# A change to a kernel

A Trainium2 kernel in Tile. Each change is traced through the code before it is run; then its result is given, and at the end why.

## The inputs

From the reference program:

~~~python
D_MODEL = 1024
BATCH = 1
SEQ = 1024
DEPTH = 1
DA_HEADS = 4
DA_QK_DIM = 64
DA_V_DIM = 2 * DA_QK_DIM
DA_QK_WIDTH = DA_HEADS * 2 * DA_QK_DIM
DA_WIDTH = DA_HEADS * DA_V_DIM
DN_HEADS = 4
DN_K_DIM = 128
DN_V_DIM = 128
DN_WIDTH = DN_HEADS * DN_V_DIM
DN_QKV_WIDTH = DN_HEADS * (2 * DN_K_DIM + DN_V_DIM)
CONV_WIDTH = 4
CHUNK = 64
MIX_WIDTH = DA_WIDTH + DN_WIDTH
D_FF = 4 * D_MODEL
Q_BLOCK = 128
EPS = 1e-6
IN_WIDTH = 2 * DA_QK_WIDTH + DA_WIDTH + DN_QKV_WIDTH + DN_WIDTH + 2 * DN_HEADS
SPLIT_1 = DA_QK_WIDTH
SPLIT_2 = SPLIT_1 + DA_QK_WIDTH
SPLIT_3 = SPLIT_2 + DA_WIDTH
SPLIT_4 = SPLIT_3 + DN_QKV_WIDTH
SPLIT_5 = SPLIT_4 + DN_WIDTH
SPLIT_6 = SPLIT_5 + DN_HEADS
kernel_name = "hymba_diffattn_gdn_sqrelu"
_drawn_inputs = setup_inputs
def setup_inputs(seed: int = 0) -> dict:
    key = jax.random.key(seed)
    ks = jax.random.split(key, 20)
    f32 = jnp.float32
    nrm = lambda k, shape, s: jax.random.normal(k, shape, f32) * s
    dt = jnp.exp(jax.random.uniform(ks[12], (DEPTH, DN_HEADS), f32, math.log(1e-3), math.log(1e-1)))
    return {
        "x": jax.random.normal(ks[0], (BATCH, SEQ, D_MODEL), f32),
        "norm1_w": 1.0 + nrm(ks[1], (DEPTH, D_MODEL), 0.02),
        "w_in": nrm(ks[2], (DEPTH, D_MODEL, IN_WIDTH), D_MODEL ** -0.5),
        "lambda_q1": nrm(ks[3], (DEPTH, DA_QK_DIM), 0.1),
        "lambda_k1": nrm(ks[4], (DEPTH, DA_QK_DIM), 0.1),
        "lambda_q2": nrm(ks[5], (DEPTH, DA_QK_DIM), 0.1),
        "lambda_k2": nrm(ks[6], (DEPTH, DA_QK_DIM), 0.1),
        "q_norm_w": 1.0 + nrm(ks[7], (DEPTH, DA_QK_DIM), 0.02),
        "k_norm_w": 1.0 + nrm(ks[8], (DEPTH, DA_QK_DIM), 0.02),
        "da_out_norm_w": 1.0 + nrm(ks[9], (DEPTH, DA_V_DIM), 0.02),
        "conv_w": nrm(ks[10], (DEPTH, CONV_WIDTH, DN_QKV_WIDTH), CONV_WIDTH ** -0.5),
        "A_log": jnp.log(jax.random.uniform(ks[11], (DEPTH, DN_HEADS), f32, 1.0, 16.0)),
        "dt_bias": dt + jnp.log(-jnp.expm1(-dt)),
        "dn_out_norm_w": 1.0 + nrm(ks[13], (DEPTH, DN_V_DIM), 0.02),
        "w_out": nrm(ks[14], (DEPTH, MIX_WIDTH, D_MODEL), MIX_WIDTH ** -0.5),
        "norm2_w": 1.0 + nrm(ks[15], (DEPTH, D_MODEL), 0.02),
        "w_up": nrm(ks[16], (DEPTH, D_MODEL, D_FF), D_MODEL ** -0.5),
        "w_down": nrm(ks[17], (DEPTH, D_FF, D_MODEL), D_FF ** -0.5),
    }
def setup_inputs(seed=0):
    import zlib
    import numpy as np
    out = dict(_drawn_inputs(seed))
    spreads = {}
    factors = {'lambda_q1': 4.156,
     'lambda_k1': 3.019,
     'lambda_q2': 8.0,
     'q_norm_w': 5.334,
     'k_norm_w': 5.876,
     'da_out_norm_w': 5.063,
     'dn_out_norm_w': 7.342,
     'norm2_w': 3.504}
    for name, (base, spread) in spreads.items():
        noise = np.random.default_rng([zlib.crc32(name.encode()), seed]).standard_normal(out[name].shape)
        drawn = base * np.exp(spread * noise) if base else spread * noise
        out[name] = __import__('jax').numpy.asarray(drawn.astype(out[name].dtype))
    for name, factor in factors.items():
        out[name] = (out[name] * factor).astype(out[name].dtype)
    return out
~~~

## The kernel

This version passes the check below. Parts that the changes do not touch are left out, as marked.

~~~python
import math
from contextlib import ExitStack
import concourse.bass as bass
import concourse.tile as tile
from concourse import mybir
from concourse.masks import make_identity
from concourse._compat import with_exitstack
F32 = mybir.dt.float32
F32R = mybir.dt.float32r
BF16 = mybir.dt.bfloat16
AF = mybir.ActivationFunctionType
ALU = mybir.AluOpType
AX = mybir.AxisListType
PSUM = bass.MemoryType.PSUM
DRAM = bass.MemoryType.DRAM
P = 128
SEQ = 1024
DM = 1024
KB = DM // P
NT = SEQ // P
HEADS = 4
DQK = 64
FF = 4096
# ... lines 24 to 30 stand in the diff
SCAN_START = 24000.0
AHEAD = 3
MODES = 270.0
SLACK = 300.0
PE_SLACK = 500.0
class Task:
    def __init__(self, prio, gen, group):
        self.prio, self.gen, self.group = prio, gen, group
        self.done, self.ready, self.want, self.issued = None, 0.0, None, None
class Interleave:
    HOP = 180.0
    def __init__(self, now):
        self.now = self.t = self.clock = now
        self.free = dict.fromkeys("SVGP", now)
        self.held, self.streams, self.tasks, self.count, self.open = {}, [], [], 0, {}
    def add(self, prio, gen, delay=0.0, res=None):
        self.streams.append([prio, self.count, gen, self.now + delay, res])
# ... lines 48 to 52 left out
    def task(self, prio, gen, group=None):
        self.count += 1
        x = Task((prio, self.count), gen, group)
        x.ready = self.t + self.HOP
        self.open[group] = self.open.get(group, 0) + 1
        self.tasks.append(x)
        self.go_on(x)
        return x
# ... lines 61 to 73 left out
    def starts(self):
        found = []
        for x in self.tasks:
# ... lines 77 to 79 left out
            else:
                t = self.at(x.want)
                if t is not None:
                    found.append((max(x.ready, t, self.clock), x, t))
        return found
    def step(self, to):
        while True:
# ... lines 87 to 92 left out
            if isinstance(x.want, tuple):
# ... lines 94 to 98 left out
                x.ready = max(x.ready, self.t + self.HOP)
# ... lines 100 to 105 left out
    def hold(self, res, until=1e12):
        self.held[res] = until
    def leave(self, res):
        self.held[res] = self.t + self.HOP
    def first(self, name):
        both = ("qsc", "rsc") if name == "sc" else [(name, i) for i in range(2)]
        return min(both, key=lambda x: self.held.get(x, 0.0))
    def bank(self, name, at=0.0):
        yield at, [name]
# ... lines 115 to 127 stand in the diff
        while self.streams or self.tasks:
            event = self.step(self.now)
            if event is None and not self.streams:
                break
            at = [self.at(x[3]) for x in self.streams]
            at = [1e12 if t is None else max(t, self.until(x[4])) for t, x in zip(at, self.streams)]
            i = next((i for m in (PE_SLACK, 0.0) for i, t in enumerate(at) if t <= self.now - m), None)
            if i is None:
                nxt = min([*at, 1e12 if event is None else event])
# ... lines 137 to 145 left out
def act(n, accum=False):
    return "S", 55.0 + 0.83 * n + (280.0 if accum else 0.0)
def vec(n, extra=0.0):
    return "V", 68.0 + 1.045 * n + extra
def powr(n):
    return "G", 400.0 + 158.0 * n
def load(latency=2500.0):
    return "P", 480.0, latency
STORE = "G", 590.0, 4200.0
def when(f):
    return lambda: -1e12 if f() else None
# ... lines 157 to 163 left out
):
    nc = tc.nc
    V, S, G, T = nc.vector, nc.scalar, nc.gpsimd, nc.tensor
# ... lines 167 to 171 left out
    dram = ctx.enter_context(tc.tile_pool(name="dram", bufs=1, space=DRAM))
    hpool = ctx.enter_context(tc.tile_pool(name="hpool", bufs=1))
    wctx = ctx.enter_context(ExitStack())
    wpool = wctx.enter_context(tc.tile_pool(name="wpool", bufs=1, side="right"))
# ... lines 176 to 184 left out
        pool, shape, dt, bufs = FORMS[tag]
# ... lines 186 to 190 left out
    for tag in ("wraw", "wL0", 0, 1, 2, "wL1", "padL", "wH0", "nss", "nr", "nrt", 3, "wH1", "padH"):
        if tag in FORMS:
            ahead[tag] = laid(tag)
        elif tag in range(4):
            smalls.append((wpool, whpool)[tag // 3].tile([P, 32], F32, name=f"small{tag}"))
        else:
            (wpool if tag == "padL" else whpool).tile([P, 8 if tag == "padL" else 80], F32, name=tag)
    zg_d = dram.tile([NT, P, 512], F32, name="zg_d")
    park_d = dram.tile([HEADS, NT, P, 5, P], F32, name="park_d")
    mixn_d = dram.tile([NT, P, 512], F32, name="mixn_d")
    mixa_d = dram.tile([NT, P, 256], F32, name="mixa_d")
# ... lines 202 to 208 stand in the diff
    ud = {i: dram.tile([FF // 512, P, 2, 512], F32, name=f"ud{i}") for i in range(1, 8)}
    hH = hpool.tile([P, KB, SEQ], F32R, name="hH")
    hL = hpool.tile([P, KB, SEQ], F32R, name="hL")
    def load_unit(src, k0=0, nk=KB):
        width = src.shape[-1]
        wh, wl = staged("wH"), staged("wL")
# ... lines 215 to 217 left out
        for k in range(0, nk, st):
            raw = laid("wraw")[:, :st * width].rearrange("p (k c) -> p k c", k=st)
            nc.sync.dma_start(raw, src[:, k0 + k:k0 + k + st, :])
            S.copy(wh[:, k:k + st, :], raw)
            V.tensor_tensor(wl[:, k:k + st, :], raw, wh[:, k:k + st, :].bitcast(F32), ALU.subtract)
# ... lines 223 to 228 left out
    def nat(ps, tb, w, c0, c1, k0=0, nk=KB):
# ... lines 230 to 244 left out
    def rstd(o, ss, scale, eps, pool, tag, n):
        t = pool.tile([P, n], F32, tag=tag, name=tag) if pool else laid(tag)
        V.tensor_scalar(t, ss, scale, eps, ALU.mult, ALU.add)
        G.tensor_tensor(o, t, neghalf[:, :n], ALU.pow)
# ... lines 249 to 263 left out
    pj = pctx.enter_context(tc.tile_pool(name="pj", bufs=2, space=PSUM))
    p1ctx = ctx.enter_context(ExitStack())
    ph = p1ctx.enter_context(tc.tile_pool(name="ph", bufs=2, space=PSUM, side="right"))
    pm = p1ctx.enter_context(tc.tile_pool(name="pm", bufs=2, space=PSUM, side="right"))
    pt_ = p1ctx.enter_context(tc.tile_pool(name="pt_", bufs=2, space=PSUM, side="right"))
    spctx = ExitStack()
    sp = spctx.enter_context(tc.tile_pool(name="sp", bufs=1, reuse_waits="tile"))
    gpctx = ExitStack()
    gp = gpctx.enter_context(tc.tile_pool(name="gp", bufs=1))
    n1ctx = ExitStack()
    n1 = n1ctx.enter_context(tc.tile_pool(name="n1", bufs=1, side="right"))
    ab = const.tile([P, NT, 8], F32, name="ab")
    def z_unit():
        ops = [staged(t).rearrange("p (k c) -> p k c", k=KB) for t in ("wH", "wL")]
        raws = []
        for k in range(0, KB, 2):
            raw = n1.tile([P, 2 * UC], F32, tag="wraw", name="wraw", bufs=8)
# ... lines 281 to 286 left out
    def load_xT(tb, parts=1):
# ... lines 288 to 317 left out
        ps = pool.tile([P, 512], F32, tag=tag, name="ps_z")
# ... lines 319 to 328 left out
        ps = pool.tile([P, 512], F32, tag=tag, name="ps_z")
# ... lines 330 to 334 left out
    def z_gate(tb, u, ps, raw=False):
# ... lines 336 to 359 left out
    def z_square(tb):
        ss = n1.tile([P, 1], F32, tag="nss", name="nss", bufs=4)
        S.activation(xts[tb], xts[tb], AF.Square, accum_out=ss)
# ... lines 363 to 368 left out
        S.activation(diags[tb], ident, AF.Copy, scale=roots[tb])
    def z_spread(tb):
        ps = pm.tile([P, 512], F32, tag="pm", name="ps_r")
# ... lines 372 to 406 left out
    with tc.manual_schedule(engines={T.engine, V.engine, S.engine, G.engine}):
# ... lines 408 to 436 left out
        parts = z_scale_parts(3)
# ... lines 438 to 443 left out
        pools = {3: (pj, "pj"), 4: (ph, "ph"), 5: (pt_, "pt"), 6: (pj, "pj"), 7: (ph, "ph")}
# ... lines 445 to 454 left out
        for tb in range(3, NT):
            for u in range(2):
                nxt, at = spread_at.get((tb, u), (None, 0))
                z[tb, u] = z_mm(tb, u, *pools[tb], nxt, at)
                if nxt is not None:
                    parts = z_scale_parts(nxt)
# ... lines 461 to 488 left out
    rows = gp.tile([50, P], F32, name="rows")
# ... lines 490 to 494 left out
    ps = ph.tile([P, 512], F32, tag="ph", name="ps_pv")
# ... lines 496 to 507 left out
    V.tensor_reduce(lams, lamp, axis=AX.X, op=ALU.add)
# ... lines 509 to 515 left out
    cidx = lambda h, c: 8 * h + c
    hc = lambda t: t.rearrange("p (h c) -> p h c", h=4)
    v4 = lambda t: t.rearrange("p (c d) -> p c d", d=P)
# ... lines 519 to 526 left out
    S.activation(hc(beta), bv, AF.Exp, scale=-1.0)
# ... lines 528 to 536 left out
    S.activation(e, au, AF.Exp, scale=-1.0)
# ... lines 538 to 555 left out
    ps = ph.tile([P, 512], F32, tag="ph", name="ps_g")
# ... lines 557 to 574 left out
    def ta(name, bufs, dt=F32):
        return sa.tile([P, 512], dt, tag=name, name=name, bufs=bufs)
    ssq, ssk, rq, bp, kds, vsc = smalls + [sp.tile([P, 32], F32, name=n) for n in ("kds", "vsc")]
# ... lines 578 to 626 left out
    def cols4(t, h, hf):
        return t[:, 8 * h + 4 * hf:8 * h + 4 * hf + 4]
# ... lines 629 to 632 left out
    def transposed(src):
        ps = pt_.tile([P, 512], F32, tag="pt", name="ps_t")
        for c in range(4):
            T.transpose(ps[:, c * P:(c + 1) * P], src[:, c * P:(c + 1) * P], ident)
        return ps
    def gram(l, r):
        ps = pm.tile([P, 512], F32, tag="pm", name="ps_m")
        for c in range(4):
            cs = slice(c * P, (c + 1) * P)
# ... lines 642 to 645 left out
        for hf in range(2):
# ... lines 647 to 672 left out
    for h, hf, y, th in skew(dn_proj(1)):
# ... lines 674 to 676 left out
        ps = transposed(k2)
        psm = gram(k2, k2)
        kn = ta("kn", 2)
# ... lines 680 to 690 left out
        for c in range(4):
            i = cidx(h, 4 * hf + c)
            cs = slice(c * P, (c + 1) * P)
# ... lines 694 to 707 left out
    def horner(hs, hf):
        pb, z = {}, {}
        for h in hs:
            gb = gbs[h]
            for b in range(4):
                bs = slice(32 * b, 32 * b + 32)
                p0 = 32 * h + 8 * b + 4 * hf
                nc.sync.dma_start(v4(gb[bs, :])[:, :, bs], fsg_d[p0:p0 + 4, :].rearrange("c (r k) -> r c k", k=32))
            z[h] = sp.tile([P, 512], F32, tag="lw", name="W", bufs=10)
            V.transpose(z[h], gb)
        for h in hs:
# ... lines 719 to 723 left out
            V.tensor_tensor(v4(pb[h])[:, :, 0:96], v4(ps)[:, :, 0:96], bc_mask(blk)[:, :, 0:96], ALU.mult)
        for m in (96, 64, 32):
            for h in hs:
# ... lines 727 to 730 left out
                zv, pv4 = v4(z[h])[0:m, :, P - m:P], v4(ps)[0:m, :, 0:m]
                if m == 96:
                    V.tensor_tensor(zv, zv, pv4, ALU.subtract)
                else:
                    S.activation(zv, pv4, AF.Copy, scale=-1.0)
        for h in hs:
            V.tensor_tensor(v4(z[h]), v4(z[h]), bc_col(cols4(vsc, h, hf)), ALU.mult)
            W[h, hf] = z[h]
    V.reciprocal(rvs, vsc)
    V.tensor_tensor(neg_eg, neg_eg, rvs, ALU.mult)
    inverse = invert()
    for h, hf, q2 in skew(dn_proj(0)):
# ... lines 743 to 755 stand in the diff
            cs = slice(c * P, (c + 1) * P)
            V.scalar_tensor_tensor(qk[:, cs], psm[:, cs], bp[:, i:i + 1], dts[h, hf][:, cs], ALU.mult, ALU.mult)
        park(h, hf, 4, qk)
        next(inverse, None)
    for _ in inverse:
        pass
    heads = [((h, h + 1), hf) for hf in range(2) for h in (0, 2)]
    for h, hf, v2 in skew(dn_proj(2)):
        vs = ta("kn", 2)
        V.transpose(vs, v2)
        put_blocks(park_d[h, 4 * hf:4 * hf + 4, :, 2, :].rearrange("c p d -> (c p) d"), vs)
        if hf == 0:
            horner(*heads.pop(0))
# ... lines 769 to 775 left out
    pB = s2ctx.enter_context(tc.tile_pool(name="pB", bufs=1, space=PSUM, **left))
# ... lines 777 to 783 left out
    sr = dctx.enter_context(tc.tile_pool(name="sr", bufs=1, **right))
    sdctx = ExitStack()
    sd = sdctx.enter_context(tc.tile_pool(name="sd", bufs=1, **right))
    px = qctx.enter_context(tc.tile_pool(name="px", bufs=1, space=PSUM, **right))
    scctx = ctx.enter_context(ExitStack())
    qsc = scctx.enter_context(tc.tile_pool(name="qsc", bufs=1, space=PSUM, **right))
    flow = Interleave(BEGIN)
    flow.free.update(BEFORE)
# ... lines 792 to 795 left out
    def bank_tile(pool, res, name):
        return pool.tile([P, 512], F32, tag=f"{res[0]}{res[1]}", name=name)
    state = dict(scan=False, proj=False, attn=False, free=False, out=False, o1=0, o2=0, gates=0, begun=0, units=0,
                 rows=0, started=0, popped=0, valued=0, first=False, op=0)
    pools, T_ops = {}, []
    tctx, tpctx = ExitStack(), ExitStack()
    HF = (slice(0, 64), slice(64, 128))
    TR = 110.0
    def fp32(n):
# ... lines 805 to 814 stand in the diff
    def plan(gate, srcs, make):
        job = dict(gate=gate, make=make, n=len(srcs), ready=[])
        jobs.append(job)
        pieces.extend(srcs)
        return job
    def plan_unit(gate, src, k0=0, nk=KB):
# ... lines 821 to 828 left out
    def weight_loads():
        for i, src in enumerate(pieces):
            yield when(lambda i=i: rounds[0] > i - 2)
            t = laid("wraw")[:, :512].rearrange("p (k c) -> p k c", k=src.shape[1])
            yield load(0.0)
            nc.sync.dma_start(t, src)
            landings.append((t, flow.t + 4500.0))
    def weight_rounds():
        i = 0
        for job in jobs:
            yield when(job["gate"])
            for hi, lo in job["make"](job):
                yield lambda i=i: landings[i][1] if len(landings) > i else None
                raw = landings[i][0]
                yield act(512, )
                S.copy(hi, raw)
                yield vec(512)
                V.tensor_tensor(lo, raw, hi.bitcast(F32), ALU.subtract)
                job["ready"].append(flow.t + flow.HOP)
                i += 1
                rounds[0] = i
    def scan():
# ... lines 851 to 862 left out
                rr[h] = sb.tile([P, P], F32, tag="sr", name="sr", bufs=4)
# ... lines 864 to 879 left out
        loads = flow.task(2, chunk_loads(0))
        for c in range(NT):
# ... lines 882 to 891 left out
            if c > 1:
                yield when(lambda: state["o2"] >= c - 1), None
            for h in range(HEADS):
# ... lines 895 to 898 left out
            if c + 1 < NT:
                loads = flow.task(2, chunk_loads(c + 1))
            yield t, None
            Sold = dict(St)
            for h in range(HEADS):
                yy[h] = y4[:, h * P:(h + 1) * P]
                if c < NT - 1:
                    T.matmul(PA[h], pk[:, h, 1, :], yy[h], start=True, stop=True)
            if c < NT - 1:
# ... lines 908 to 910 left out
            if c < NT - 1:
                yield t, None
    ends = {}
    def scan_out(c, Sold, yy):
        pkb, zg = {}, {}
        def chunk_loads():
            yield when(lambda: state["o2"] >= c)
            for h in range(HEADS):
                pkb[h] = sb.tile([P, 2, P], F32, tag="pkb", name="pkb", bufs=5)
                yield load(4800.0)
                nc.sync.dma_start(pkb[h], park_d[h, c, :, 3:5, :])
        def gate_load():
            yield when(lambda: state["gates"] >= c)
            zg[0] = sb.tile([P, 512], F32, tag="zgt", name="zgt", bufs=1)
# ... lines 925 to 931 stand in the diff
            for h in range(HEADS):
                T.matmul(o1[:, h * P:(h + 1) * P], pkb[h][:, 0, :], Sold[h], start=True, stop=True)
            flow.hold("pB")
            flow.pe(4 * fp32(P))
            def decayed():
                yield vec(512)
                V.tensor_tensor(v4(oc), v4(o1), bc_col(eg[:, c::8]), ALU.mult)
                flow.leave("pB")
            t = flow.task(1, decayed())
            state["o1"] += 1
            yield t, "pB"
        else:
            state["o1"] += 1
        o2 = pB.tile([P, 512], F32, tag="pB", name="ps_o2")
        for h in range(HEADS):
            T.matmul(o2[:, h * P:(h + 1) * P], pkb[h][:, 1, :], yy[h], start=True, stop=True)
        flow.hold("pB")
        flow.pe(4 * fp32(P))
        state["o2"] += 1
        def finished():
# ... lines 952 to 954 left out
            else:
                yield act(512)
                S.copy(oc, o2)
            flow.leave("pB")
            if c > 0:
                yield ends[c - 1]
# ... lines 961 to 966 stand in the diff
            f = sb.tile([P, 4], F32, tag="of", name="of", bufs=2)
            yield from root(f, so, 1.0 / P, sb, "oft", 4)
            yield vec(4)
            V.tensor_tensor(f, f, rq[:, c::8], ALU.mult)
            yield gates
            zgt = zg[0]
            for h in range(HEADS):
# ... lines 974 to 981 left out
            if c == NT - 1:
                s2ctx.close()
                spctx.close()
                mp = ctx.enter_context(tc.tile_pool(name="mp", bufs=1, **left))
                pools["mp"] = mp
                for tb in tiles:
                    accs[tb] = row_tile("acc")
                pools["a2"] = bctx.enter_context(tc.tile_pool(name="a2", bufs=1, **left))
                pools["be"] = bctx.enter_context(tc.tile_pool(name="be", bufs=2, **left))
                pools["rsc"] = scctx.enter_context(tc.tile_pool(name="rsc", bufs=1, space=PSUM, **right))
                state["scan"] = True
        ends[c] = flow.task(3, finished())
    def row_tile(name):
        return pools["mp"].tile([P, DM], F32, tag="row", name=name, bufs=8)
    xs_at = {}
    def x_loads():
        yield when(lambda: state["scan"])
        for tb in tiles:
# ... lines 1000 to 1006 stand in the diff
        return "pj", state["bank"]
    state.update(bank=1)
    negq = {h: (smalls[0], smalls[3])[h // 2][:, h % 2 * 16:h % 2 * 16 + 16] for h in range(HEADS)}
# ... lines 1010 to 1016 stand in the diff
        state["chains"] += 1
        yield vec(32)
        pT = small("pT")
        V.transpose(pT, parts.pop((kind, h))[0])
# ... lines 1021 to 1033 stand in the diff
        else:
            for m in range(2):
                yield load(2500.0)
                nc.sync.dma_start(L[64 * m:64 * m + 64].rearrange("p (a t) -> p a t", a=2),
                                  ss_d[i].rearrange("(m a p t) -> m p a t", m=2, a=2, t=16)[m])
            yield vec(16)
            V.tensor_tensor(rs, L[:, 0:16], L[:, 16:32], ALU.add)
        rr = small("rr", 16)
        yield from root(rr, rs, 1.0 / DQK, sr, "rt", 16, 2)
        if kind == 0:
            yield vec(16)
            V.tensor_scalar(negq[h], rr, -1.0, None, ALU.mult)
            roots_at[h] = flow.t + flow.HOP
        else:
            yield STORE
            nc.gpsimd.dma_start(rk_d[h].rearrange("m (p t) -> (m p) t", t=16), rr)
            yield None
            roots_at[4 + h] = flow.t
        state["chains"] -= 1
    def stored_half(kind, h, hf, a):
        yield STORE
        nc.gpsimd.dma_start(qk_d[4 * kind + h][:, 512 * hf:512 * hf + 512], a)
        yield None
        state["rows"] -= 1
        kept_at[kind, h, hf] = flow.t
    def squares(kind, h, hf, r, ps, first):
        if first:
            yield NORM_START
        yield when(lambda: state["rows"] < 3)
        state["rows"] += 1
        yield act(512)
        a = sd.tile([P, 512], F32, tag="a", name="qk", bufs=3)
        S.activation(a, ps, AF.Copy, scale=qw if kind == 0 else kw)
# ... lines 1067 to 1072 stand in the diff
        flow.leave(r)
        yield vec(512)
        part = parts.setdefault((kind, h), [None, 0])
# ... lines 1076 to 1084 stand in the diff
        yield act(512)
        a = sd.tile([P, 512], F32, tag="a", name="v", bufs=3)
        S.copy(a, ps)
        flow.leave(r)
        yield STORE
        nc.gpsimd.dma_start(v_d[:, :, tb, :].rearrange("h t e -> t h e"), a.rearrange("p (h e) -> p h e", h=HEADS))
        yield None
# ... lines 1092 to 1098 stand in the diff
            state["units"] += 2
        def spent(n):
            flow.pe(3 * n * fp32r(512) + (INVERSES if state["units"] < 4 else 0.0))
        for kind, g in STEPS:
            state["begun"] = i
            if kind == 2:
                ja, jb = jobs[i], jobs[i + 1]
                for j in range(0, NT, 2):
                    rs = [turn_bank() for _ in range(2)]
                    ps = []
                    for half in range(2):
                        job = (ja, jb)[half]
                        wh, wl = job["w"] if job["ready"] else (None, None)
                        for x in range(2):
                            tb = j + x
                            sl = slice(tb * P, (tb + 1) * P)
                            yield piece_ready(job, 0), rs[x] if half == 0 else None
                            if half == 0:
                                flow.hold(rs[x])
# ... lines 1118 to 1127 left out
                            if half == 1:
                                flow.task(1, v_row(tb, rs[x], ps[x]), "sd")
                                taken()
                        if half == 0 and j == NT - 2:
# ... lines 1132 to 1136 left out
            for hl, hf in ((0, 1), (1, 1), (0, 0), (1, 0)) if last else ((0, 0), (0, 1), (1, 0), (1, 1)):
                sl = slice(512 * hf, 512 * hf + 512)
                cs = slice(hl * P, (hl + 1) * P)
# ... lines 1140 to 1144 left out
                for k in range(KB):
                    T.matmul(ps, wh[:, k, cs], hH[:, k, sl], start=(k == 0), stop=False)
                    T.matmul(ps, wh[:, k, cs], hL[:, k, sl], start=False, stop=False)
                    T.matmul(ps, wl[:, k, cs], hH[:, k, sl], start=False, stop=(k == KB - 1))
# ... lines 1149 to 1151 left out
                flow.task(1, squares(kind, 2 * g + hl, hf, r, ps, state["units"] == 0), "sd")
                taken()
                if last and hl == 1:
                    over.update(range(4 * hf, 4 * hf + 4))
            i += 1
        yield when(lambda: not flow.open["sd"]), None
# ... lines 1158 to 1161 left out
        pools["ax"] = dctx.enter_context(tc.tile_pool(name="ax", bufs=1, **right))
        def weights():
            yield load(4700.0)
            nc.sync.dma_start(w2b0[0], norm2_w.partition_broadcast(P))
            state["w2b0"] = True
        flow.task(3, weights(), "att")
        state["proj"] = True
    w2b0 = []
    state.update(w2b0=False)
    heads, values_of = {}, {}
    def head_loads(h, pool, gate, value_gate):
        yield when(gate)
# ... lines 1174 to 1193 stand in the diff
        vt = pools[pool].tile([P, NT, P], F32, tag="vt", name="vt")
        step = NT if h else 2
        for i in range(0, NT, step):
            yield when(lambda: v_kept.issuperset(range(i, i + step)))
            yield load(6300.0 if step == NT else 3500.0)
            nc.sync.dma_start(vt[:, i:i + step], v_d[h][:, i:i + step])
            yield None
            values_of[h] = vt, i + step
    queries = {}
    def query_loads():
# ... lines 1204 to 1210 stand in the diff
        yield flow.t
        raw = qa[:, 1].bitcast(F32)
        yield act(P)
        S.copy(qa[:, 0], raw)
        yield vec(P)
        V.tensor_tensor(qa[:, 1], raw, qa[:, 0].bitcast(F32), ALU.subtract)
        queries[u] = qa, flow.t + flow.HOP
    order = [(0, t) for t in range(NT)] + [(1, t) for t in range(NT)]
    order += [(h, t) for t in reversed(range(NT)) for h in (2, 3)]
    ready = []
    def scores():
        asked, group, holders, joins = [0], [], ([], []), set()
        def open_unit(u):
            h, tb = order[u]
            KS = heads[h]
# ... lines 1226 to 1231 left out
            mx = ap.tile([P, 2, 2], F32, tag="mx", name="mx", bufs=4)
            bi = mx[:, 2 - npc]
            freed = []
            for m in range(2):
                asked[0] += 1
                later = state["scan"] and asked[0] % 3 == 0
                pe.append((pools["be"] if later else ae).tile([P, SEQ], F32, tag="pexp", name="pexp"))
                held = holders[later]
                held.append((u, m))
                before = held[-1 - (2 if later else 4)] if len(held) > (2 if later else 4) else None
                freed.append(when(lambda x=before: x is None or (x[0] in joins if x[1] else state["popped"] > x[0])))
            exps, entry = [], [h, tb, pe[0], None, None]
            def expo(m):
                e = pe[m][:, :n]
                yield act(n, True)
                S.activation(e, e, AF.Exp, scale=negq[h][:, 8 * m + tb:8 * m + tb + 1], bias=bi[:, m:m + 1],
                             accum_out=ssum[:, m:m + 1])
            def piece(pc, sc, name):
                cs = slice(pc * pl, pc * pl + pl)
# ... lines 1251 to 1275 left out
            def products(pc, name):
                sc = pools["rsc"] if name == "rsc" else qsc
                sc = sc.tile([P, 2, 512], F32, tag="sc", name="ps_sc")
                cs = slice(pc * pl, pc * pl + pl)
# ... lines 1280 to 1300 left out
        while u < len(order):
# ... lines 1302 to 1318 left out
            names = sorted(("qsc", "rsc"), key=lambda x: flow.held.get(x, 0.0))
# ... lines 1320 to 1326 left out
            elif u < len(order) and order[u][1] < 4 and flow.held.get(names[1], 0.0) <= flow.now and fits(u, flow.now):
# ... lines 1328 to 1331 left out
            closed()
    def values():
        outs = []
        for u in range(len(order)):
            yield lambda: ready[0][4].done if ready else None, None
# ... lines 1337 to 1343 stand in the diff
            ats = []
            for g in range(0, tb + 1, 4):
                r = yield from flow.bank("px")
                ng = min(4, tb + 1 - g)
                pt = bank_tile(px, r, "ps_at")
# ... lines 1349 to 1354 left out
                at = ap.tile([P, 512], F32, tag="at", name="at", bufs=2)
                def copied(r=r, at=at, pt=pt, ng=ng):
                    yield act(ng * P)
                    S.copy(at[:, :ng * P], pt[:, :ng * P])
                    flow.leave(r)
                ats.append((at, flow.task(1, copied(), "att")))
            yield when(lambda: h in values_of and values_of[h][1] > tb), None
            vt = values_of[h][0]
            r = yield from flow.bank("px", at=ats[0][1])
            po = bank_tile(px, r, "ps_o")
# ... lines 1365 to 1371 left out
            def put_out(u=u, h=h, tb=tb, r=r, po=po, ri=ri):
# ... lines 1373 to 1384 left out
                sq = ap.tile([P, P], F32, tag="osq2", name="osq2", bufs=1)
# ... lines 1386 to 1409 left out
    tiles = list(reversed(range(NT)))
    landed, hns, rows_of, rows_got, loads = {}, {}, {}, {}, []
    stored = {}
    state.update(rows_due=0)
# ... lines 1414 to 1442 left out
    def turn_last():
# ... lines 1444 to 1466 left out
        pools["tp"] = tp = tpctx.enter_context(tc.tile_pool(name="tp", bufs=1, **left))
        for i in range(3):
            T_ops.append([tp.tile([P, 4, 512], F32R, tag=f"T{i}{x}", name=f"T{i}{x}") for x in "hl"])
        pools["uz"] = tpctx.enter_context(tc.tile_pool(name="uz", bufs=1, **left))
        pools["te"] = te = tctx.enter_context(tc.tile_pool(name="te", bufs=1, **left))
        pools["w2b"] = te.tile([P, DM], F32, name="w2b1")
# ... lines 1473 to 1482 left out
    state.update(closing=False, w2b=False)
    def outproj():
# ... lines 1485 to 1507 left out
        def norm2(tb, pos, after):
# ... lines 1509 to 1513 left out
            early = not state["closing"]
# ... lines 1515 to 1517 left out
            ss = laid("nss")
# ... lines 1519 to 1569 left out
        banks["X1"] = qctx.enter_context(tc.tile_pool(name="pl", bufs=1, space=PSUM, **left)).tile(
# ... lines 1571 to 1575 left out
    state.update(back=0)
# ... lines 1577 to 1579 left out
    def turn_a(hn, d):
# ... lines 1581 to 1584 left out
        for i in range(2):
# ... lines 1586 to 1590 left out
            def taken(i=i, r=r, ps=ps):
                psv = ps.rearrange("p (k t) -> p k t", k=4)
                ks = slice(4 * i, 4 * i + 4)
                yield act(512)
                S.copy(keep[:, i], psv)
                yield act(512)
                S.copy(hH[:, ks, sl], psv)
                yield vec(512)
                V.tensor_tensor(hL[:, ks, sl], psv, hH[:, ks, sl].bitcast(F32), ALU.subtract)
                flow.leave(r)
                if i == 1:
                    normed_at[d] = flow.t + flow.HOP
            ts.append(flow.task(1, taken()))
        state["back"] += 1
    def turn_b(hn, d):
# ... lines 1606 to 1608 left out
        for i in range(2):
# ... lines 1610 to 1614 left out
            def taken(i=i, r=r, p=p):
                yield act(512)
                S.copy(hn[i], p)
                flow.leave(r)
# ... lines 1619 to 1656 left out
            t = row_tile("raw").rearrange("p (k c) -> p k c", k=4)
# ... lines 1658 to 1677 left out
    def prod_up(ps, op, p, h, start, stop):
        cs = slice(p * P, p * P + P)
# ... lines 1680 to 1688 left out
        yield max(normed_at[d] for d in range(4)), None
# ... lines 1690 to 1711 left out
    state.update(second=False)
    def read_first():
        a0 = pools["uz"].tile([P, 2, 512], F32, tag="ua0", name="ua0")
        yield act(1024)
        S.copy(a0, banks["X0"])
# ... lines 1717 to 1721 left out
        S.activation(a0, a0, AF.Square)
        yield load(0.0)
        nc.sync.dma_start(ud[1][0], a0)
        u[0] = {"a": a0}
    def act2(t, src=None):
        S.activation(t, t if src is None else src, AF.Relu)
        S.activation(t, t, AF.Square)
    pools["ap"] = ap
    NJ = 0
    for kind, g in STEPS:
        for k0 in (0, 4) if kind == 2 else (0,):
            gate = lambda i=NJ: state["begun"] >= i - 1
            if kind == 2:
                plan_unit(gate, w_v, k0, 4)
            else:
                plan_unit(gate, w_units[2 * kind + g])
            NJ += 1
    for i, (k0, n) in enumerate(((4, 0), (4, 1), (0, 0), (0, 1))):
        plan_unit(lambda i=i: state["begun"] >= 5 + i, w_halves[n], k0, 4)
    plan_first(lambda: state["first"], 0)
    plan_first(lambda: state["second"] and state["out"], 1)
    flow.add(0, scan())
    flow.add(2, values())
    flow.add(3, scores())
# ... lines 1746 to 1751 stand in the diff
    flow.task(3, mix_loads())
    flow.task(3, feed())
    flow.task(1, query_loads(), "att")
    flow.task(2, head_loads(0, "ap", lambda: 4 in roots_at, lambda: True), "att")
    flow.task(3, head_loads(1, "a2", lambda: state["scan"] and 5 in roots_at,
                            lambda: True), "att")
    flow.task(2, head_loads(2, "ap", lambda: 6 in roots_at and state["started"] >= NT, lambda: state["valued"] >= NT),
              "att")
    flow.task(2, head_loads(3, "a2", lambda: 7 in roots_at and state["started"] >= 2 * NT,
                            lambda: state["valued"] >= 2 * NT), "att")
# ... lines 1762 to 1769 left out
    octx.enter_context(tc.tile_pool(name="pad", bufs=1, **right)).tile([P, 40], F32, name="pad")
    op_ = octx.enter_context(tc.tile_pool(name="op", bufs=1, **right))
    uctx = ctx.enter_context(ExitStack())
    for name, cx, tags in (("ur0", tpctx, []), ("up1", uctx, ["b", "s4"]), ("up0", uctx, ["ud", "c", "s3"])):
        pool = cx.enter_context(tc.tile_pool(name=name, bufs=1, **left))
        ups.update((tag, pool) for tag in tags)
        if not tags:
            ur0 = pool.tile([P, 4, 512], F32, name="ur0")
    ups["ua0"] = pools["uz"]
    X = [banks["X0"], banks["X1"]]
    Y, Z = banks["Y"], banks["Z"]
    H_OPS.update({6: T_ops[0], 7: T_ops[1], 4: T_ops[2]})
# ... lines 1782 to 1792 left out
                t = row_tile("raw").rearrange("p (k c) -> p k c", k=4)
# ... lines 1794 to 1810 left out
    early = {}
# ... lines 1812 to 1814 left out
    def rounded(g, i):
        early[g, i] = [op_.tile([P, 4, 256], F32R, tag="op", name="op", bufs=5) for _ in range(2)]
# ... lines 1817 to 1820 left out
    def held(stage, tbs=range(4)):
# ... lines 1822 to 1925 left out
    W_AT = dict(a=(0, lo), b=(0, hi), d=(1, hi), c=(1, lo))
    halves = [(kg, i, s) for kg in range(NK) for i in (1, 5, 6, 3, 7, 2, 4) for s in range(2)]
    def dn_raw(kg, n, s):
        h, cs = W_AT[n]
# ... lines 1930 to 1949 left out
    def down(kg, wd, i, flip, n, out, start, stop):
# ... lines 1951 to 1953 left out
        def leave(t):
            tb = t + (4 if half == 0 else 0)
            o = accs[tb][:, ns]
            V.tensor_tensor(o, o, bank[t], ALU.add)
            if kg == NK - 1 and i in (2, 3, 7, 4):
                nc.sync.dma_start(out2[tb * P:(tb + 1) * P, ns], o)
        for s in range(2):
# ... lines 1961 to 1963 left out
            raw = urs[max(m - 1, 0) % 4]
# ... lines 1965 to 1991 left out
    pools["uc"] = tpctx.enter_context(tc.tile_pool(name="uc", bufs=1, **left))
# ... lines 1993 to 2060 left out
~~~

## The check

Each version is built for the chip and then run in the instruction-level simulator with its race detector on. The run must end, and the outputs must be finite and agree with the reference within bounds. A version can fail by a data race, a semaphore race, a deadlock, NaN or inf, wrong values, a read of memory that it has not written, or a refusal by the build. The simulator fills memory that was never written with NaN and refuses most reads of bytes that still belong to an earlier tile. Tile gives a tile its slot at its first write; tiles of one tag take their slots in the order in which the code first writes them, while other ready work may be reordered; a deadlock over slots is found when the kernel is built.

## Change 1, to the kernel above

~~~diff
--- before.py
+++ after.py
@@ -24,7 +24,7 @@
 EPS = 1e-6
 LAM_INIT = 0.8 - 0.6 * math.exp(0.0)
 UC = 260
-NORM_START = 12000.0
+NORM_START = 10000.0
 INVERSES = 650.0
 BEGIN = -8400.0
 BEFORE = dict(P=BEGIN + 2000.0)
@@ -115,13 +115,6 @@
         res = self.first(name)
         self.held[res] = 1e12
         return res
-    def taken(self, name):
-        while True:
-            yield lambda: self.until([name]) if self.until([name]) < 1e11 else None
-            if self.until([name]) <= self.t:
-                res = self.first(name)
-                self.held[res] = 1e12
-                return res
     def until(self, res):
         return self.held.get(self.first(res[0]) if isinstance(res, list) else res, 0.0)
     def run(self):
@@ -202,7 +195,7 @@
     fsx_d = dram.tile([P, 1024], F32, name="fsx_d")
     fsg_d = dram.tile([P, 1024], F32, name="fsg_d")
     qk_d = [dram.tile([P, SEQ], F32, name=f"qk_d{i}") for i in range(2 * HEADS)]
-    ss_d = [dram.tile([4 * SEQ], F32, name=f"ss_d{i}") for i in range(2 * HEADS)]
+    ss_d = [dram.tile([4 * SEQ], F32, name=f"ss_d{i}") for i in range(3 * HEADS)]
     rk_d = [dram.tile([2, SEQ], F32, name=f"rk_d{i}") for i in range(HEADS)]
     v_d = dram.tile([HEADS, P, NT, P], F32, name="v_d")
     acc_d = dram.tile([NT, P, DM], F32, name="acc_d")
@@ -743,13 +736,7 @@
         k2 = ta("kr", 2)
         nc.sync.dma_start(v4(k2), park_d[h, 4 * hf:4 * hf + 4, :, 0, :].rearrange("c p d -> p c d"))
         park(h, hf, 3, q2)
-        ps = transposed(q2)
         psm = gram(k2, q2)
-        sq = ta("kn", 2)
-        for c in range(4):
-            i = cidx(h, 4 * hf + c)
-            S.activation(sq[:, c * P:(c + 1) * P], ps[:, c * P:(c + 1) * P], AF.Square, accum_out=ssq[:, i:i + 1])
-        rstd(cols4(rq, h, hf), cols4(ssq, h, hf), float(P), EPS * P, sp, "rqt", 4)
         qk = ta("qk", 2)
         for c in range(4):
             i = cidx(h, 4 * hf + c)
@@ -805,10 +792,10 @@
         return max(2.0 * n / 2.4, 106.7) * 2.0 + 5.0
     def fp32r(n):
         return max(n / 2.4 + 13.3, 112.0)
-    def root(o, ss, scale, pool, tag, n, bufs=1):
+    def root(o, ss, scale, pool, tag, n, bufs=1, eps=EPS):
         yield vec(n)
         t = pool.tile([P, n], F32, tag=tag, name=tag, bufs=bufs) if pool else laid(tag)
-        V.tensor_scalar(t, ss, scale, EPS, ALU.mult, ALU.add)
+        V.tensor_scalar(t, ss, scale, eps, ALU.mult, ALU.add)
         yield powr(n)
         G.tensor_tensor(o, t, neghalf[:, :n], ALU.pow)
     pieces, jobs, landings, rounds = [], [], [], [0]
@@ -925,7 +912,8 @@
             yield load(4800.0)
             nc.sync.dma_start(zg[0], zg_d[c])
         loads, gates = flow.task(2, chunk_loads()), flow.task(3, gate_load())
-        yield loads, "pB"
+        yield loads, None
+        yield lambda: ends[c - 2].done if c > 1 else 0.0, "pB"
         oc = sb.tile([P, 512], F32, tag="oc", name="oc", bufs=2)
         if c > 0:
             o1 = pB.tile([P, 512], F32, tag="pB", name="ps_o1")
@@ -961,6 +949,7 @@
             so = sb.tile([P, 4], F32, tag="so", name="so", bufs=2)
             osq = sb.tile([P, P], F32, tag="osq", name="osq", bufs=1)
             for h in range(HEADS):
+                yield lambda: roots_at.get(8 + h)
                 i = cidx(h, c)
                 yield act(P, True)
                 S.activation(osq, oc[:, h * P:(h + 1) * P], AF.Square, scale=rq[:, i:i + 1], accum_out=so[:, h:h + 1])
@@ -1000,7 +989,7 @@
             yield load(5300.0)
             nc.sync.dma_start(accs[tb], x2[tb * P:(tb + 1) * P, :])
             xs_at[tb] = flow.t + flow.HOP
-            yield flow.t + 700.0
+            yield flow.t + 3000.0
     accs, over = {}, set()
     def turn_bank():
         state["bank"] = 1 - state["bank"]
@@ -1010,7 +999,7 @@
     parts, roots_at, kept_at = {}, {}, {}
     STEPS = ((1, 0), (0, 0), (2, 0), (1, 1), (0, 1))
     def small(tag, n=32):
-        return sr.tile([P, n], F32, tag=tag, name=tag, bufs=2)
+        return sr.tile([P, n], F32, tag=tag, name=tag, bufs=4 if tag == "part" else 2)
     def chain(kind, h):
         i = 4 * kind + h
         yield when(lambda: state["chains"] < 2)
@@ -1021,13 +1010,20 @@
         yield STORE
         nc.gpsimd.dma_start(ss_d[i].rearrange("(p t) -> p t", t=32), pT)
         L, rs = small("L"), small("rs", 16)
-        if kind == 0:
+        if kind != 1:
             for ti in range(4):
                 yield load(2500.0)
                 nc.sync.dma_start(L[32 * ti:32 * ti + 32], ss_d[i].rearrange("(x i t) -> x i t", i=4, t=32)[:, ti])
             yield vec(32)
-            Lt = small("Lt")
+            Lt = pT
             V.transpose(Lt, L)
+            if kind == 2:
+                yield vec(32)
+                V.tensor_reduce(rs[:, 0:NT], Lt.rearrange("p (a b) -> p b a", a=4), axis=AX.X, op=ALU.add)
+                yield from root(rq[:, 8 * h:8 * h + 8], rs[:, 0:NT], float(P), sr, "rt", NT, 2, EPS * P)
+                roots_at[8 + h] = flow.t + flow.HOP
+                state["chains"] -= 1
+                return
             lv = Lt.rearrange("p (m a b) -> p m a b", m=2, a=2)
             yield vec(16)
             V.tensor_tensor(rs.rearrange("p (m b) -> p m b", m=2), lv[:, :, 0], lv[:, :, 1], ALU.add)
@@ -1067,6 +1063,8 @@
         flow.task(1, stored_half(kind, h, hf, a), "sd")
         yield act(512)
         S.activation(ps, ps, AF.Square)
+        yield when(lambda: not state["tq"])
+        state["tq"] = True
         yield vec(512, 25)
         tq = sd.tile([P, 512], F32, tag="tq", name="tq", bufs=1)
         V.transpose(tq, ps)
@@ -1076,9 +1074,40 @@
         if part[0] is None:
             part[0] = small("part")
         V.tensor_reduce(part[0][:, 16 * hf:16 * hf + 16], tq.rearrange("p (b i) -> p b i", i=32), axis=AX.X, op=ALU.add)
+        state["tq"] = False
         part[1] += 1
         if part[1] == 2:
             flow.task(2, chain(kind, h), "att")
+    def delta_squares():
+        for i in range(2 * HEADS):
+            h, hf = i // 2, i % 2
+            yield when(lambda: state["rows"] < 3)
+            state["rows"] += 1
+            a = sd.tile([P, 512], F32, tag="a", name="dq", bufs=3)
+            yield load(5000.0)
+            nc.sync.dma_start(v4(a), park_d[h, 4 * hf:4 * hf + 4, :, 3, :].rearrange("c p d -> p c d"))
+            flow.task(1, delta_square(h, hf, a), "sd")
+            yield flow.t - 4800.0
+    def delta_square(h, hf, a):
+        yield max(flow.t, NORM_START)
+        yield act(512)
+        S.activation(a, a, AF.Square)
+        yield when(lambda: not state["tq"])
+        state["tq"] = True
+        yield vec(512, 25)
+        tq = sd.tile([P, 512], F32, tag="tq", name="tq", bufs=1)
+        V.transpose(tq, a)
+        yield vec(512)
+        state["rows"] -= 1
+        part = parts.setdefault((2, h), [None, 0])
+        if part[0] is None:
+            part[0] = small("part")
+        V.tensor_reduce(part[0][:, 16 * hf:16 * hf + 16], tq.rearrange("p (b i) -> p b i", i=32), axis=AX.X,
+                        op=ALU.add)
+        state["tq"] = False
+        part[1] += 1
+        if part[1] == 2:
+            flow.task(1, chain(2, h), "att")
     def v_row(tb, r, ps):
         yield when(lambda: state["rows"] < 3)
         state["rows"] += 1
@@ -1092,7 +1121,7 @@
         state["rows"] -= 1
         v_kept.add(tb)
     v_kept = set()
-    state.update(chains=0)
+    state.update(chains=0, tq=False)
     def da_units():
         i = 0
         def taken():
@@ -1174,20 +1203,29 @@
         KS = [pools[pool].tile([P, SEQ], F32R, tag=f"KS{s}", name=f"KS{s}") for s in range(2)]
         raw, rk = KS[1].bitcast(F32), KS[0].bitcast(F32)
         for m in range(2):
-            yield load(5200.0)
+            yield load(7000.0)
             nc.sync.dma_start(rk[HF[m]], rk_d[h][m].partition_broadcast(64))
-        yield load(5200.0)
+        yield load(7500.0)
         nc.sync.dma_start(raw, qk_d[4 + h])
         for cs in (slice(0, 512), slice(512, SEQ)):
-            r = yield from flow.taken("px")
-            ps = bank_tile(px, r, "ps_k")
+            yield when(lambda: state["proj"] or state["rows"] < 3)
+            early = not state["proj"]
+            if early:
+                state["rows"] += 1
+                flow.open["sd"] += 1
+                t = sd.tile([P, 512], F32, tag="a", name="kr", bufs=3)
+            else:
+                t = pools["ax"].tile([P, 512], F32, tag="mx", name="kr", bufs=2)
             yield vec(512)
-            V.tensor_tensor(ps, raw[:, cs], rk[:, cs], ALU.mult)
+            V.tensor_tensor(t, raw[:, cs], rk[:, cs], ALU.mult)
             yield act(512)
-            S.copy(KS[0][:, cs], ps)
+            S.copy(KS[0][:, cs], t)
             yield vec(512)
-            V.tensor_tensor(KS[1][:, cs], ps, KS[0][:, cs].bitcast(F32), ALU.subtract)
-            flow.leave(r)
+            V.tensor_tensor(KS[1][:, cs], t, KS[0][:, cs].bitcast(F32), ALU.subtract)
+            if early:
+                yield None
+                state["rows"] -= 1
+                flow.open["sd"] -= 1
         yield flow.t
         heads[h] = KS
         yield when(value_gate)
@@ -1204,7 +1242,7 @@
         for u, (h, tb) in enumerate(order):
             yield when(lambda: state["started"] > u - 2 and (0, h, tb // 4) in kept_at)
             qa = ap.tile([P, 2, P], F32R, tag="qa", name="qa", bufs=3)
-            yield load(2800.0)
+            yield load(3800.0)
             nc.sync.dma_start(qa[:, 1].bitcast(F32), qk_d[h][:, tb * P:(tb + 1) * P])
             flow.task(1, query_split(u, qa), "att")
     def query_split(u, qa):
@@ -1337,7 +1375,7 @@
             h, tb, pe, ri, _t = ready[0]
             got = None
             if h >= 2 and tb not in rows_of:
-                yield when(lambda: "ax" in pools and len(rows_of) + state["rows_due"] <= 1
+                yield when(lambda: "ax" in pools and 3 in heads and len(rows_of) + state["rows_due"] <= 1
                            and stored.get(tb) == 2), None
                 rows_of[tb] = pools["ax"].tile([P, 512], F32, tag="mx", name="mx", bufs=2)
                 got = rows_got[tb] = flow.task(2, blocks(rows_of[tb][:, 0:256], mixa_d[tb]), "att")
@@ -1746,6 +1784,7 @@
     flow.add(4, da_units())
     flow.add(1.5, turn_last())
     flow.add(5, outproj())
+    flow.task(2, delta_squares(), "sd")
     flow.task(4, weight_loads())
     flow.task(4, weight_rounds())
     flow.task(5, x_loads())
~~~

### Trace

**Step 1. Hunks in order.**
- `NORM_START` goes from 12000 to 10000, a modelled time.
- `Interleave.taken` is removed.
- `ss_d` grows from 8 to 12 DRAM tiles.
- The q stage loses `transposed(q2)` (PSUM tag `pt`), `sq` (tag `kn`), the `ssq` accumulation and the `rstd` into `rq`.
- `root` gains `eps`.
- `scan_out` waits for `ends[c - 2].done` before `oc`. `finished` waits for `roots_at[8 + h]`.
- `x_loads` is paced more slowly.
- `small("part")` has 4 slots. `chain` handles kind 2, and `Lt` becomes `pT`.
- `squares` takes a flag `tq`. `delta_squares` and `delta_square` are new.
- `head_loads` stages in SBUF (`sd` tag `a`, or `ax` tag `mx`) instead of PSUM `px`.
- `query_loads` latency changes. `values` also waits for `3 in heads`. A task is added in group `sd`.

**Step 2. Does the new `rq` hold the same numbers?** Before, q2 was transposed (tokens to partitions) and squared with a sum over d, so q2 has d on partitions. The load `park_d[h, 4*hf:4*hf+4, :, 3, :]` as `c p d -> p c d` uses slot 3, the one `park(h, hf, 3, q2)` names, and the pattern used for k2.
- Let d = 32a+j and token = 32b+i. The 32×32 transpose gives tq[32a+i, 32b+j]; the reduction over j gives part[32a+i, b], with b = 0..15 for hf 0 and 16..31 for hf 1.
- `V.transpose(pT, part)` gives pT[32a+b, i]. Stored flat, that is (32a+b)·32+i = 1024a + token.
- `L[32ti:...]` reads x·128 + ti·32 + t. With token = 128c+32ti+t, x = 8a+c, 32 rows for each ti.
- The transpose gives Lt[32ti+t, 8a+c]. `p (a b) -> p b a`, a=4, gives [P, 8, 4]; summing a leaves rs[token in chunk, c].

As a sample, token 300 is b=9, i=12; its flat address is 1024a+300, so c=2, ti=1, t=12 and partition 44, which is 300−256. `rq[:, 8h:8h+8]` matches `cidx`.

**Step 3. Scale and epsilon.** Before: `float(P), EPS * P`. Now `root(..., float(P), sr, "rt", NT, 2, EPS * P)` binds n=8, bufs=2, eps=EPS·P. The [P,8] and [P,16] tiles of tag `rt` share a slot sized to the larger. The values agree.

**Step 4. Who writes `rq` before its reads?** The printed reads are `scale=rq[:, i:i+1]` and `rq[:, c::8]`. The first comes after `yield lambda: roots_at.get(8 + h)`; the second comes after all four h have passed that line. Keys 0..3, 4..7 and 8..11 are disjoint. The write is emitted first, so dependency tracking sees write then read. `negq` uses smalls[0] and smalls[3], while `rq` is smalls[2]: no clobber. `ssq` has no printed reader left before `negq` writes its bytes.

**Step 5. `pT` reused as `Lt`.** The store reads `pT`, the DMAs fill `L` from DRAM, then `V.transpose(pT, L)` overwrites `pT`. The load depends on the store through `ss_d[i]`, and the tracked write-after-read covers the rest. `chains < 2` leaves two live `pT`, matching two slots. The kind 2 branch decrements `chains` after the `pow` is emitted, when every reader of rs and rt is in program order.

**Step 6. Slots of `a`.** All users count `rows`, at most 3, with three slots. `delta_square` decrements after `V.transpose(tq, a)` is emitted; the early head path decrements after its last subtract. First writes may come in another order than the `tile()` calls, which is harmless because slots go at first write. Three delta loads can hold all rows until 10000, but that wait is on a clock, not on another task.

**Step 7. `tq`, one slot.** Both users set `state["tq"]` before the transpose and clear it after the reduction. A waiter for `tq` may hold a row, while the holder needs only V and a `part`. No cycle in the generators.

**Step 8. Can a fifth `part` precede the first's release?** A part lives from its first half's reduction until `V.transpose(pT, ...)` in a chain. No line bounds the number alive; only `chains < 2` throttles their release. If a fifth were written on V before any of the four live ones was read there, V would wait on itself. From 10000 on, four delta parts compete with k parts (1,0), then (1,1). A DA unit costs 24·226.6 ≈ 5440 plus 650. If two results are banked by 10000, the third comes near 16000, the fourth near 22000, the q head near 28000. Two chains start around 12000 and free their parts at once, leaving about three delta parts or a mix plus (1,1): up to 4. A chain with one store and four loads lasts some 10000 to 18000, so the next starts near 22000 to 28000, on that timeline about when part (0,0) arrives. The margin is thin, and whether latencies add up depends on left-out scheduler lines. Not shown to fail; it stays open.

**Step 9. `scan_out`.** At c=0 and 1 `oc` takes two fresh slots. At c=2 it reuses the slot of c=0 after `ends[0].done`, and `ends[0]` was made at the end of `scan_out(0)`. At c=7 it waits for `ends[5]`. `finished(0)` needs the delta chains, which need rows, V, S, G and loads, but no scan progress. The cycle is absent.

**Step 10. `ax` tag `mx`, two slots.** Head 3 begins at `started >= 16`, so head 1 is already in `heads`; at most two heads convert together, one tile each. `rows_of` tiles hold slots long, but now come after `3 in heads`, when every `kr` tile has its last read emitted. Head 3 publishes `heads[3]` before its value gate, and started 16 covers only heads 0 and 1, so the wait of `values` at (2,7) does not feed back.

**Step 11. Closing `sd`.** `da_units` waits for `not flow.open["sd"]`. The delta tasks are in that group, and the early head path adds 1 by hand. `early` is decided at resumption, and no printed yield separates `pools["ax"]` from `proj = True`. Chains use `sr`, which outlives `sd`.

**Step 12. Operands and space.** `tensor_tensor` on SBUF and in-place Square on SBUF are legal; the KS copies still write F32R. In `sr`, `part` adds two [P,32] slots and `Lt` removes two: net 0. The removed `pt` transposes take only their own readers along. No printed line calls `flow.taken`.

**Step 13. Weighing.** The values agree exactly in layout, and each new read has a gate. The riskiest new access is the scan's read of `rq`, closed by `yield lambda: roots_at.get(8 + h)`. The remaining danger is a slot deadlock over `part`, possible only if chains lag beyond the estimate. A pass is the likelier outcome.

Verdict before the run: it passes the check (chance of passing: 79 in 100).

### Result

The version passed the check.

## Why change 1 passed

A near version deadlocked:

~~~text
DeadlockException: Deadlock detected!
Tile tq_3054 (needed by I-3055, InstStreamTranspose from kernel.py::1090) is waiting for a slot of tag 'tq' (without tag= or offset=, a tile's tag is its name) of pool 'sd' (bufs=1); all of that tag's slots are held by tq_3047.
Tile wraw_3090 (needed by I-3114, InstDMACopy from kernel.py::821) is waiting for a slot of tag 'wraw' (without tag= or offset=, a tile's tag is its name) of pool 'wpool' (bufs=2); all of that tag's slots are held by wraw_3016, wraw_3039.
If the tiles on a line above must be live at the same time, raise bufs= for their tag or give some of them another tag.
[cut]
~~~

From that version to this one (the hunks that bear on the fault; 4 others are left out):

~~~diff
--- before.py
+++ after.py
@@ -1063,4 +1064,6 @@
         yield act(512)
         S.activation(ps, ps, AF.Square)
+        yield when(lambda: not state["tq"])
+        state["tq"] = True
         yield vec(512, 25)
         tq = sd.tile([P, 512], F32, tag="tq", name="tq", bufs=1)
@@ -1072,31 +1075,38 @@
             part[0] = small("part")
         V.tensor_reduce(part[0][:, 16 * hf:16 * hf + 16], tq.rearrange("p (b i) -> p b i", i=32), axis=AX.X, op=ALU.add)
+        state["tq"] = False
         part[1] += 1
         if part[1] == 2:
             flow.task(2, chain(kind, h), "att")
     def delta_squares():
-        yield NORM_START
         for i in range(2 * HEADS):
             h, hf = i // 2, i % 2
-            yield when(lambda: state["rows"] < 2)
+            yield when(lambda: state["rows"] < 3)
             state["rows"] += 1
             a = sd.tile([P, 512], F32, tag="a", name="dq", bufs=3)
             yield load(5000.0)
             nc.sync.dma_start(v4(a), park_d[h, 4 * hf:4 * hf + 4, :, 3, :].rearrange("c p d -> p c d"))
-            yield act(512)
-            S.activation(a, a, AF.Square)
-            yield vec(512, 25)
-            tq = sd.tile([P, 512], F32, tag="tq", name="tq", bufs=1)
-            V.transpose(tq, a)
-            yield None
-            state["rows"] -= 1
-            yield vec(512)
-            if hf == 0:
-                part = small("part")
-            V.tensor_reduce(part[:, 16 * hf:16 * hf + 16], tq.rearrange("p (b i) -> p b i", i=32), axis=AX.X,
-                            op=ALU.add)
-            if hf:
-                parts[2, h] = [part, 2]
-                flow.task(2, chain(2, h), "att")
+            flow.task(1, delta_square(h, hf, a), "sd")
+            yield flow.t - 4800.0
+    def delta_square(h, hf, a):
+        yield max(flow.t, NORM_START)
+        yield act(512)
+        S.activation(a, a, AF.Square)
+        yield when(lambda: not state["tq"])
+        state["tq"] = True
+        yield vec(512, 25)
+        tq = sd.tile([P, 512], F32, tag="tq", name="tq", bufs=1)
+        V.transpose(tq, a)
+        yield vec(512)
+        state["rows"] -= 1
+        part = parts.setdefault((2, h), [None, 0])
+        if part[0] is None:
+            part[0] = small("part")
+        V.tensor_reduce(part[0][:, 16 * hf:16 * hf + 16], tq.rearrange("p (b i) -> p b i", i=32), axis=AX.X,
+                        op=ALU.add)
+        state["tq"] = False
+        part[1] += 1
+        if part[1] == 2:
+            flow.task(1, chain(2, h), "att")
     def v_row(tb, r, ps):
         yield when(lambda: state["rows"] < 3)
@@ -1112,5 +1122,5 @@
         v_kept.add(tb)
     v_kept = set()
-    state.update(chains=0)
+    state.update(chains=0, tq=False)
     def da_units():
         i = 0
~~~

The easiest place to break is `tq`, a tag with one slot in `sd`. `squares` and `delta_square` both first-write a `tq` on the Vector queue, yield `vec(512)`, and only then emit the `tensor_reduce` that reads it. If the other generator emits its transpose in that gap, that transpose waits for the slot, while the reduction that would free it stands later on the same in-order queue.

The near version has no flag. Its message says the tile needed by an `InstStreamTranspose` waits for tag 'tq' with bufs=1, held by `tq_3047`. Its `delta_squares` issued one delta reduction before the next transpose, so the holder is likely a tile of `squares`; the message does not name the holder's code.

Here each user passes `yield when(lambda: not state["tq"])`, sets the flag with no yield between, and writes `state["tq"] = False` only after its reduction is emitted. Every reduction therefore precedes the next `tq` transpose on that queue. The slot rule comes from the check's text and the message, the fixed order on the Vector queue from `tc.manual_schedule(engines={T.engine, V.engine, S.engine, G.engine, nc.sync.engine})` around `flow.run()`. Four hunks are left out, so the number of `part` slots in the near version is not shown. The printed part of the message names no `part`, and whether four were needed is not run.

On a chip. No chip run of this version is shown, and a pass in the simulator leaves that open.

The trace in hindsight. Step 7 decided it: it saw that both users set the flag before the transpose and clear it after the reduction, though it never spelled out the queue-order deadlock that this prevents, and step 13 named the `rq` gate as riskiest instead. Step 8 is false in "costs 24·226.6 ≈ 5440 plus 650": `INVERSES` is added once per `k`, eight times a result, and only while `state["units"] < 4`, and `taken` adds 2, so only the first two results carry it; the third and fourth cost 5440. The rest of its timeline was an estimate over left-out scheduler lines. The pass settles its doubt for this build: no `part` deadlock arose with four slots. It gives no general bound on live parts.

To carry over. When a second generator starts to use a one-slot tag whose first write and last read straddle a yield on the same queue, and `tc.manual_schedule` fixes that queue's order, check that some flag or other wait keeps the other generator's first write out of that gap until the last read has been emitted.
